# A change to a kernel

A Trainium2 kernel in Tile for eight cores. Each change is traced through the code before it is run; then its result is given, and at the end why.

## The inputs

From the reference program:

~~~python
D_MODEL = 1024
BATCH = 1
SEQ = 1024
DEPTH = 1
FOX_HEAD_DIM = 64
FOX_HEADS = (D_MODEL // 2) // FOX_HEAD_DIM
FOX_WIDTH = FOX_HEADS * FOX_HEAD_DIM
RET_HEAD_DIM = 128
RET_HEADS = (D_MODEL - FOX_WIDTH) // RET_HEAD_DIM
RET_WIDTH = RET_HEADS * RET_HEAD_DIM
MIX_WIDTH = FOX_WIDTH + RET_WIDTH
D_FF = 256 * int(math.ceil(8 * D_MODEL / 3 / 256))
CONV_WIDTH = 3
Q_BLOCK = 128
RET_CHUNK = 128
ROPE_BASE = 10000.0
LN_EPS = 1e-5
GN_EPS = 1e-6
ALPHA = (2 * DEPTH) ** 0.25
BETA = (8 * DEPTH) ** -0.25
IN_SIZES = [FOX_WIDTH, FOX_WIDTH, FOX_WIDTH, FOX_HEADS,
            RET_WIDTH, RET_WIDTH, RET_WIDTH, RET_WIDTH]
IN_COLS = sum(IN_SIZES)
IN_SPLITS = [int(v) for v in np.cumsum(IN_SIZES)[:-1]]
kernel_name = "fox_retnet_hymba_deepnorm_adaln_layer"
_drawn_inputs = setup_float32
def setup_float32(seed: int = 0) -> dict:
    key = jax.random.key(0)
    ks = jax.random.split(key, 16)
    f32 = jnp.float32
    x = jax.random.normal(ks[0], (BATCH, SEQ, D_MODEL), f32)
    c = jax.random.normal(ks[1], (BATCH, D_MODEL), f32)
    w_ada = jax.random.normal(ks[2], (DEPTH, D_MODEL, 6 * D_MODEL), f32) * D_MODEL ** -0.5
    b_ada = 0.01 * jax.random.normal(ks[3], (DEPTH, 6 * D_MODEL), f32)
    col_scale = np.ones((IN_COLS,), np.float32)
    fv0 = 2 * FOX_WIDTH
    col_scale[fv0:fv0 + FOX_WIDTH] = BETA
    rv0 = 3 * FOX_WIDTH + FOX_HEADS + 2 * RET_WIDTH
    col_scale[rv0:rv0 + RET_WIDTH] = BETA
    w_in = (jax.random.normal(ks[4], (DEPTH, D_MODEL, IN_COLS), f32)
            * D_MODEL ** -0.5 * jnp.asarray(col_scale))
    b_f = 2.0 + 0.1 * jax.random.normal(ks[5], (DEPTH, FOX_HEADS), f32)
    w_out = jax.random.normal(ks[6], (DEPTH, MIX_WIDTH, D_MODEL), f32) * MIX_WIDTH ** -0.5 * BETA
    ln1_g = 1.0 + 0.02 * jax.random.normal(ks[7], (DEPTH, D_MODEL), f32)
    ln1_b = 0.02 * jax.random.normal(ks[8], (DEPTH, D_MODEL), f32)
    w_up = jax.random.normal(ks[9], (DEPTH, D_MODEL, 2 * D_FF), f32) * D_MODEL ** -0.5 * BETA
    conv_w = jax.random.normal(ks[10], (DEPTH, CONV_WIDTH, 2 * D_FF), f32) * CONV_WIDTH ** -0.5
    conv_b = 0.02 * jax.random.normal(ks[11], (DEPTH, 2 * D_FF), f32)
    w_down = jax.random.normal(ks[12], (DEPTH, D_FF, D_MODEL), f32) * D_FF ** -0.5 * BETA
    ln2_g = 1.0 + 0.02 * jax.random.normal(ks[13], (DEPTH, D_MODEL), f32)
    ln2_b = 0.02 * jax.random.normal(ks[14], (DEPTH, D_MODEL), f32)
    return {"x": x, "c": c, "w_ada": w_ada, "b_ada": b_ada, "w_in": w_in,
            "b_f": b_f, "w_out": w_out, "ln1_g": ln1_g, "ln1_b": ln1_b,
            "w_up": w_up, "conv_w": conv_w, "conv_b": conv_b, "w_down": w_down,
            "ln2_g": ln2_g, "ln2_b": ln2_b}
def setup_float32(seed=0):
    import zlib
    import numpy as np
    out = dict(_drawn_inputs(seed))
    spreads = {}
    factors = {'b_ada': 8.0,
     'b_f': 64.0,
     'ln1_g': 7.872,
     'ln1_b': 8.283,
     'conv_b': 8.0,
     'ln2_g': 7.517,
     'ln2_b': 7.871}
    for name, (base, spread) in spreads.items():
        noise = np.random.default_rng([zlib.crc32(name.encode()), seed]).standard_normal(out[name].shape)
        drawn = base * np.exp(spread * noise) if base else spread * noise
        out[name] = __import__('jax').numpy.asarray(drawn.astype(out[name].dtype))
    for name, factor in factors.items():
        out[name] = (out[name] * factor).astype(out[name].dtype)
    return out
def setup_inputs():
    return {k: jnp.asarray(v).astype(jnp.bfloat16) for k, v in setup_float32(0).items()}
~~~

## The kernel

This version passes the check below.

~~~python
import math
import numpy as np
import ml_dtypes
import concourse.bass as bass
from concourse import mybir
from concourse.kernels.custom_comms.mesh import tile_mesh_alltoall_device
from concourse.kernels.custom_comms.operand import get_peer_info
from concourse.libnrt import ArmIdentity
P = 128
BF = mybir.dt.bfloat16
F32 = mybir.dt.float32
ACTF = mybir.ActivationFunctionType
ALU = mybir.AluOpType
AX = mybir.AxisListType
GROUPS = [list(range(8))]
ALPHA = 2.0 ** 0.25
D = 1024
DFF = 2816
NT = 22
GATE = 9
WARM0 = 8
WARM1 = 6
WARM2 = 6
WARM3 = 6
def input_shard_spec():
    return {}
def _const_tables():
    bf = ml_dtypes.bfloat16
    p = np.arange(P)
    ident = np.eye(P, dtype=np.float32)
    causal_kq = (p[:, None] <= p[None, :]).astype(np.float32)
    neg_qk = np.where(p[None, :] > p[:, None], -1e30, 0.0).astype(np.float32)
    neg_kq = np.where(p[:, None] > p[None, :], -1e30, 0.0).astype(np.float32)
    cb = np.concatenate([ident, causal_kq, neg_qk, neg_kq], axis=1).astype(bf)
    pos = np.arange(1024, dtype=np.float64)
    inv = 10000.0 ** (-np.arange(0, 128, 2, dtype=np.float64) / 128)
    ang = pos[:, None] * inv[None, :]
    c, s = np.cos(ang), np.sin(ang)
    tabs = []
    for h in range(4):
        lg = np.log1p(-np.exp2(-5.0 - h))
        gq = np.exp(pos * lg)[:, None]
        gk = np.exp(-pos * lg)[:, None] * 128.0 ** -0.5
        t = np.stack([c * gq, c * gk, s * gq, s * gk], axis=1)
        t = t.reshape(8, P, 4, 64).transpose(1, 0, 2, 3)
        tabs.append(t)
    tabs = np.stack(tabs, axis=0)
    tabs = tabs.reshape(4, P, 2, 4 * 4 * 64).transpose(0, 2, 1, 3).reshape(8 * P, 4 * 4 * 64).astype(bf)
    flag = np.ones((8, P, 4), np.float32)
    flag[0, :, 0] = 0.0
    flag[0::2, :, 1] = 0.0
    flag[1::2, :, 2] = 0.0
    return cb, tabs, flag.reshape(8 * P, 4)
def kernel(tc, ins, outs):
    nc = tc.nc
    cb_np, tabs_np, flag_np = _const_tables()
    cb_d = nc.inline_tensor(cb_np, name="cb_d")
    tabs_d = nc.inline_tensor(tabs_np, name="tabs_d")
    flag_d = nc.inline_tensor(flag_np, name="flag_d")
    x_d = ins["x"][0]
    win = ins["w_in"][0].rearrange("(k p) n -> p k n", p=P)
    wada = ins["w_ada"][0].rearrange("(p k) n -> p k n", k=8)
    wout_d = ins["w_out"][0]
    wup_d = ins["w_up"][0].rearrange("(k p) n -> p k n", p=P)
    wdn_d = ins["w_down"][0].rearrange("(t p) n -> p t n", p=P)
    out_d = outs[0][0]
    sp = nc.sync
    g = nc.gpsimd
    v = nc.vector
    act = nc.scalar
    pe = nc.tensor
    perm = tc.alloc_tile_pool(name="perm", bufs=1)
    pB = tc.alloc_tile_pool(name="pB", bufs=1)
    psB = tc.alloc_tile_pool(name="psB", bufs=1, space=bass.MemoryType.PSUM)
    def small(shape, name, dt=F32, pool=None):
        return (pool or pB).tile(shape, dt, name=name)
    def ps(shape, dt=F32):
        return psB.tile(shape, dt, name="g", tag="g", bufs=6)
    def sync_dep(a, b):
        tc.add_manual_dep(a.ins, b.ins.name,
                          mybir.DependencyInfo(mybir.DependencyClass.Sync, mybir.DependencyReason.DATA),
                          reason="order")
    def order_dep(a, b):
        tc.add_manual_dep(a.ins, b.ins.name,
                          mybir.DependencyInfo(mybir.DependencyClass.NoSync, mybir.DependencyReason.DATA),
                          reason="order")
    act.preload_act_table_set("natural_log_exp_and_others")
    vA = pB.tile([48, P], BF, name="vA")
    g.dma_start(out=vA[:], in_=ins["b_ada"][0].rearrange("(a b) -> a b", b=P))
    bfall = pB.tile([P, 8], BF, name="bfall")
    g.dma_start(out=bfall[:], in_=ins["b_f"][0:1, :].partition_broadcast(P))
    cT = pB.tile([P, 8], BF, name="cT")
    sp.dma_start(out=cT[:], in_=ins["c"][0].rearrange("(p k) -> p k", k=8))
    cb = perm.tile([P, 4, P], BF, name="cb")
    xv = x_d.rearrange("(b p) d -> p b d", p=P)
    xt = pB.tile([P, 8, D], BF, name="xt")
    for b in range(2):
        sp.dma_start(out=xt[:, b, :], in_=xv[:, b, :])
    pid = nc.sync.partition_id()
    head = pid // 2
    pid_pe = nc.tensor.partition_id()
    pid_a = nc.scalar.partition_id()
    pid_v = nc.vector.partition_id()
    warm = perm.tile([P, 512], BF, name="warm")
    g.memset(warm[:], 0.0)
    def warmup(pool, n, tag="g", bufs=6):
        t_ = pool.tile([P, 512], F32, name="wm", tag=tag, bufs=bufs)
        for _ in range(n):
            pe.matmul(t_[:], lhsT=warm[:, 0:128], rhs=warm[:], start=True, stop=True)
    wa1 = pB.tile([P, 8, 256], BF, name="wa1", tag="wa1")
    sp.dma_start(out=wa1[:], in_=wada[:, :, bass.ds(pid * 256, 256)])
    sp.dma_start(out=cb[:], in_=cb_d[:].rearrange("p (a b) -> p a b", a=4))
    ident, caus, negqk, negkq = (cb[:, i, :] for i in range(4))
    chain = []
    DEPTH = 3
    EARLY = 3
    def pre(out, in_, depth=DEPTH, **kw):
        i = sp.dma_start(out=out, in_=in_, **kw)
        if len(chain) >= depth:
            sync_dep(i, chain[-depth])
        chain.append(i)
        return i
    flag = perm.tile([P, 4], F32, name="flag")
    sp.dma_start(out=flag[:], in_=flag_d[bass.ds(pid * 128, 128), :])
    for b in range(2, 4):
        pre(xt[:, b, :], xv[:, b, :], depth=EARLY)
    wqk = pB.tile([P, 8, 128], BF, name="wqk")
    pre(wqk[:, :, 0:64], win[:, :, bass.ds(pid * 64, 64)], depth=EARLY)
    pre(wqk[:, :, 64:128], win[:, :, bass.ds(512 + pid * 64, 64)], depth=EARLY)
    wrA = pB.tile([P, 8, 65], BF, name="wrA")
    pre(wrA[:, :, 0:64], win[:, :, bass.ds(1024 + pid * 64, 64)], depth=EARLY)
    pre(wrA[:, :, 64:65], win[:, :, bass.ds(1536 + pid, 1)], allow_slow_non_contiguous=True)
    for b in range(4, 8):
        pre(xt[:, b, :], xv[:, b, :])
    wrB = pB.tile([P, 8, 512], BF, name="wrB")
    for j, c0 in enumerate((2056, 2568, 1544, 3080)):
        pre(wrB[:, :, 128 * j:128 * j + 128], win[:, :, bass.ds(c0 + head * 128, 128)])
    tabs = pB.tile([P, 4, 4, 64], BF, name="tabs")
    pre(tabs[:], tabs_d[bass.ds(pid * 128, 128), :].rearrange("p (b f e) -> p b f e", b=4, f=4))
    wa2 = pB.tile([P, 8, 512], BF, name="wa2")
    pre(wa2[:, 0:4, :], wada[:, 0:4, bass.ds(2048 + pid * 512, 512)])
    pre(wa2[:, 4:8, :], wada[:, 4:8, bass.ds(2048 + pid * 512, 512)])
    vD = pB.tile([60, P], BF, name="vD")
    g.dma_start(out=vD[0:44, :], in_=ins["conv_b"][0].rearrange("(a b) -> a b", b=P))
    g.dma_start(out=vD[44:52, :], in_=ins["ln1_g"][0].rearrange("(a b) -> a b", b=P))
    g.dma_start(out=vD[52:60, :], in_=ins["ln1_b"][0].rearrange("(a b) -> a b", b=P))
    vB = pB.tile([P, P], BF, name="vB")
    vC = pB.tile([4, P], BF, name="vC")
    cwr = ins["conv_w"][0].rearrange("i (t b) -> (i t) b", b=P)
    g.dma_start(out=vB[:], in_=cwr[0:128, :])
    g.dma_start(out=vC[:], in_=cwr[128:132, :])
    lrow = perm.tile([1, 2 * D], BF, name="lrow")
    g.dma_start(out=lrow[0:1, 0:D], in_=ins["ln2_g"][0:1, :])
    g.dma_start(out=lrow[0:1, D:2 * D], in_=ins["ln2_b"][0:1, :])
    xh = pB.tile([2, D], BF, name="xh")
    pre(xh[:], x_d[bass.ds(((pid + 7) % 8) * 128 + 126, 2), :])
    wo = perm.tile([P, 8, D], BF, name="wo", tag="wo")
    for r in range(4):
        pre(wo[:, 4 + r, :], wout_d[512 + 128 * r:640 + 128 * r, :])
    for r in range(8):
        pre(wo[16 * r:16 * r + 16, 0:4, :], wout_d[64 * r:64 * r + 64, :].rearrange("(a b) n -> b a n", a=4))
    wu = []
    wu_tiles = {}
    late = []
    def load_wu(j, pool, defer=False):
        ab = []
        for s in range(2):
            if j < 2:
                w = wuA[:, 2 * j + s, :, :]
            else:
                w = pool.tile([P, 8, 256], BF, name=f"wu{j}_{s}")[:]
            src = wup_d[:, :, DFF * s + 256 * j:DFF * s + 256 * j + 256]
            if defer:
                late.append((w, src))
            else:
                for kk in range(2):
                    pre(w[:, 4 * kk:4 * kk + 4, :], src[:, 4 * kk:4 * kk + 4, :])
            ab.append(w)
        wu.append(ab)
    wuA = perm.tile([P, 4, 8, 256], BF, name="wuA", tag="wuA")
    for j in range(9):
        load_wu(j, perm, defer=j >= GATE)
    e0 = small([P, 8], "e0")
    v.tensor_single_scalar(e0[:], cT[:], -80.0, ALU.max)
    act.activation(e0[:], e0[:], ACTF.Exp, scale=-1.0)
    v.tensor_scalar_add(e0[:], e0[:], 1.0)
    v.reciprocal(e0[:], e0[:])
    cs = small([P, 8], "cs", BF)
    v.tensor_tensor(cs[:], cT[:], e0[:], ALU.mult)
    warmup(psB, WARM0)
    pm = ps([P, 512])
    for j in range(2):
        for k in range(8):
            pe.matmul(pm[:, j:j + 1], lhsT=wa1[:, k, 128 * j:128 * j + 128], rhs=cs[:, k:k + 1],
                      start=k == 0, stop=k == 7)
    m1 = perm.tile([P, 2], F32, name="m1")
    v.tensor_copy(m1[:], pm[:, 0:2])
    M1 = perm.tile([P, 8, 2], F32, name="M1")
    with tc.collective(replica_groups=GROUPS, shared_outs=[M1[:]], sems=1) as cc:
        inc = cc.remote_dma_broadcast_einops(M1[:], m1[:], remote_sem=cc.sems[0], repeat="R p f -> S p R f")
        cc.wait_inc(cc.sems[0], inc, acquire=[M1[:]])
    bada = perm.tile([P, 48], F32, name="bada")
    pv = ps([P, 1024], BF)
    pe.transpose(pv[:, 0:48], vA[:], ident[0:48, 0:48])
    v.tensor_copy(bada[:], pv[:, 0:48])
    hTt = pB.tile([P, 8, 1024], BF, name="hT")
    hT = [hTt[:, :, 0:512], hTt[:, :, 512:1024]]
    def xT(h):
        pts = []
        for kk in range(4):
            pt = ps([P, 1024], BF)
            pts.append(pt)
        for b in range(4):
            for k in range(8):
                c0 = 512 * (k % 2) + 128 * b
                pe.transpose(pts[k // 2][:, c0:c0 + 128], xt[:, 4 * h + b, 128 * k:128 * k + 128], ident)
        return pts
    def xE(h, pts):
        ops = []
        for k in range(8):
            src = pts[k // 2][:, 512 * (k % 2):512 * (k % 2) + 512]
            if k in (0, 2, 3, 5, 6):
                ops.append(lambda k=k, src=src: v.tensor_scalar(hT[h][:, k, :], src, sc1[:, k:k + 1], sh1[:, k:k + 1],
                                                                op0=ALU.mult, op1=ALU.add))
            else:
                ops.append(lambda k=k, src=src: act.activation(hT[h][:, k, :], src, ACTF.Identity,
                                                               scale=sc1[:, k:k + 1], bias=sh1[:, k:k + 1]))
        return ops
    def run(*lists):
        for i in range(max(len(l) for l in lists)):
            for l in lists:
                if i < len(l):
                    l[i]()
    tc_man = tc.manual_schedule(engines={mybir.EngineType.PE, mybir.EngineType.Activation, mybir.EngineType.DVE,
                                        mybir.EngineType.Pool})
    tc_man.__enter__()
    pts0 = xT(0)
    warmup(psB, WARM1)
    M1f = M1[:].rearrange("p r j -> p (r j)")
    sh1 = small([P, 8], "sh1")
    v.tensor_tensor(sh1[:], M1f[:, 0:8], bada[:, 0:8], ALU.add)
    sc1 = small([P, 8], "sc1")
    v.scalar_tensor_tensor(sc1[:], M1f[:, 8:16], 1.0, bada[:, 8:16], ALU.add, ALU.add)
    def hblk(k, i):
        return hT[i // 4][:, k, 128 * (i % 4):128 * (i % 4) + 128]
    vfx = pB.tile([P, 8, 65], BF, name="vfx")
    g.memset(vfx[:, :, 64:65], 1.0)
    qA = pB.tile([P, 1024], BF, name="qA")
    kA = pB.tile([P, 1024], BF, name="kA")
    g.memset(qA[64:128, :], 0.0)
    g.memset(kA[64:128, :], 0.0)
    g.memset(qA[64:67, :], 1.0)
    g.memset(kA[96:98, :], 1.0)
    on8 = small([P, 8], "on8")
    g.memset(on8[:], 1.0)
    causf = small([P, P], "causf")
    g.tensor_copy(causf[:], caus)
    onesf = small([P, P], "onesf")
    g.memset(onesf[:], 1.0)
    gneps = small([P, 1], "gneps")
    g.memset(gneps[:], 1e-6)
    lneps = perm.tile([P, 1], F32, name="lneps")
    g.memset(lneps[:], 1e-5)
    sendF = perm.tile([64, 8, 130], BF, name="sendF")
    sendR = perm.tile([P, 8, 130], BF, name="sendR")
    recvF = perm.tile([P, 4, 130], BF, name="recvF")
    recvR = perm.tile([P, 4, 2, 130], BF, name="recvR", tag="recvR")
    g.memset(sendF[:, 0, 0:2], 0.0)
    g.memset(sendR[:, 0, 0:2], 0.0)
    ones = perm.tile([P, P], BF, name="ones")
    g.memset(ones[:], 1.0 / D)
    onesb = perm.tile([P, P], BF, name="onesb")
    g.memset(onesb[:], 1.0)
    zf = small([P, 8], "zf")
    bff = small([P, 8], "bff")
    v.tensor_copy(bff[:], bfall[:])
    bfo = small([P, 1], "bfo")
    held = {}
    def rowA_mm(i):
        pa = held["a", i] = ps([P, 4, 128])
        for ii in range(4):
            for k in range(8):
                pe.matmul(pa[:, ii, 0:65], lhsT=hblk(k, i + ii), rhs=wrA[:, k, :], start=k == 0, stop=k == 7)
    def rowA_ev(i):
        pa = held["a", i]
        act.copy(vfx[:, i:i + 4, 0:64], pa[:, :, 0:64])
        v.tensor_scalar(zf[:, i:i + 4].unsqueeze(2), pa[:, :, 64:65], bfo[:], None, op0=ALU.add)
    def qk_mm(h):
        pq = held["qk", h] = ps([P, 512])
        for k in range(8):
            pe.matmul(pq[:], lhsT=wqk[:, k, :], rhs=hT[h][:, k, :], start=k == 0, stop=k == 7)
    def qk_ev(h):
        pq = held["qk", h]
        act.activation(qA[0:64, 512 * h:512 * h + 512], pq[0:64, :], ACTF.Copy, scale=0.125)
        v.tensor_copy(kA[0:64, 512 * h:512 * h + 512], pq[64:128, :])
    mixF = pB.tile([P, 8, 64], BF, name="mixF", tag="wa1")
    mixR = pB.tile([P, 4, P], BF, name="mixR")
    negm = small([P, 8], "negm")
    negp = small([P, 4, 2], "negp")
    mspl = pB.tile([P, 8, 2], BF, name="mspl")
    vrow = pB.tile([P, 4, 128], BF, name="vrow")
    psR = psB.tile([P, 512], F32, name="R")
    mv = pB.tile([P, 4, 2], F32, name="mv")
    rg = pB.tile([P, 4, P], F32, name="rg")
    Rall = perm.tile([P, 8, P], BF, name="Rall")
    Rt = perm.tile([P, P], BF, name="Rt")
    Rf = pB.tile([P, P], BF, name="Rf")
    kTs = pB.tile([P, 4, P], BF, name="kTs")
    qTs = pB.tile([P, 4, P], BF, name="qTs")
    kr = pB.tile([P, 4, 2, 64], BF, name="kr")
    qr = pB.tile([P, 4, 2, 64], BF, name="qr")
    own0 = (pid_pe % 2) * 512
    def rowB_half(j, part, ii):
        if ii == 0:
            held["b", j, part] = ps([P, 2, 256])
        pb = held["b", j, part]
        for k in range(8):
            pe.matmul(pb[:, ii, :], lhsT=hTt[:, k, bass.ds(own0 + 128 * (2 * j + ii), 128)],
                      rhs=wrB[:, k, 256 * part:256 * part + 256], start=k == 0, stop=k == 7)
    def rowB_ev(j, part):
        pb = held["b", j, part]
        a = slice(2 * j, 2 * j + 2)
        raw = held["raw", j, part] = pB.tile([P, 2, 2, 64], BF, name="raw", tag="raw", bufs=3)
        act.copy(raw[:].rearrange("p a b c -> p a (b c)"), pb[:, :, 0:128])
        if part:
            v.tensor_single_scalar(rg[:, a, :], pb[:, :, 128:256], -40.0, ALU.max)
        else:
            act.copy(vrow[:, a, :], pb[:, :, 128:256])
    def rope(j, part):
        raw = held["raw", j, part]
        a = slice(2 * j, 2 * j + 2)
        cosb = tabs[:, a, 1 - part, :].unsqueeze(2).to_broadcast([P, 2, 2, 64])
        sinb = tabs[:, a, 3 - part, :].unsqueeze(2).to_broadcast([P, 2, 2, 64])
        t1 = pB.tile([P, 2, 2, 64], BF, name="t1", tag="t1", bufs=2)
        t2 = pB.tile([P, 2, 2, 64], BF, name="t2", tag="t2", bufs=2)
        rr = qr if part else kr
        return [lambda: v.tensor_tensor(t1[:], raw[:], cosb, ALU.mult),
                lambda: v.tensor_tensor(t2[:], raw[:], sinb, ALU.mult),
                lambda: v.tensor_tensor(rr[:, a, 0, :], t1[:, :, 0, :], t2[:, :, 1, :], ALU.subtract),
                lambda: v.tensor_tensor(rr[:, a, 1, :], t1[:, :, 1, :], t2[:, :, 0, :], ALU.add)]
    def retT(part):
        ptr = ps([P, 1024], BF)
        for i in range(4):
            pe.transpose(ptr[:, 128 * i:128 * i + 128], (qr if part else kr)[:, i, :, :].rearrange("p a b -> p (a b)"),
                         ident)
        act.copy((qTs if part else kTs)[:].rearrange("p a b -> p (a b)"), ptr[:, 0:512])
    sms = {}
    Rbs = {}
    def retR(i):
        pe.matmul(psR[:, 0:128], lhsT=kr[:, i, :, :].rearrange("p a b -> p (a b)"), rhs=vrow[:, i, :],
                  start=i == 0, stop=True, skip_group_check=True)
        if i < 3:
            Rbs[i + 1] = pB.tile([P, P], BF, name="Rb", tag="Rb", bufs=3)
            act.copy(Rbs[i + 1][:], psR[:, 0:128])
        else:
            act.copy(Rt[:], psR[:, 0:128])
            with tc.collective(replica_groups=GROUPS, shared_outs=[Rall[:]], sems=1) as cc:
                inc = cc.remote_dma_broadcast_einops(Rall[:], Rt[:], remote_sem=cc.sems[0],
                                                     repeat="R p f -> S p R f")
                cc.wait_inc(cc.sems[0], inc, acquire=[Rall[:]])
    sm = pB.tile([P, 4, P], BF, name="sm")
    def retS(j):
        pst = ps([P, 512])
        for ii in range(2):
            i = 2 * j + ii
            pe.matmul(pst[:, 128 * ii:128 * ii + 128], lhsT=kTs[:, i, :], rhs=qTs[:, i, :], start=True, stop=True)
        v.tensor_tensor(sm[:, 2 * j:2 * j + 2, :], pst[:, 0:256].rearrange("p (a b) -> p a b", a=2),
                        caus.unsqueeze(1).to_broadcast([P, 2, P]), ALU.mult)
    def retF():
        act.activation(Rf[:], Rall[:, bass.ds((pid_a + 7) % 8, 1), :].rearrange("p a b -> p (a b)"), ACTF.Copy,
                       scale=flag[:, 1:2])
    rsd = small([P, 4], "rsd")
    sgt = pB.tile([P, 4, P], F32, name="sgt")
    def retO_mm(j):
        po = held["o", j] = ps([P, 512])
        for ii in range(2):
            i = 2 * j + ii
            pi = po[:, 128 * ii:128 * ii + 128]
            pe.matmul(pi, lhsT=sm[:, i, :], rhs=vrow[:, i, :], start=True, stop=False)
            if i:
                pe.matmul(pi, lhsT=qTs[:, i, :], rhs=Rbs[i][:], start=False, stop=False)
            pe.matmul(pi, lhsT=qTs[:, i, :], rhs=Rf[:], start=False, stop=True)
    def retO_st(j):
        po = held["o", j]
        for ii in range(2):
            bs = held["bs", ii] = pB.tile([P, 6], F32, name="bs", tag="bs", bufs=4)
            v.bn_stats(bs[:], po[:, 128 * ii:128 * ii + 128])
        for ii in range(2):
            v.bn_aggr(mv[:, 2 * j + ii, :], held["bs", ii][:])
        a = slice(2 * j, 2 * j + 2)
        act.activation(rsd[:, a], mv[:, a, 1], ACTF.Ln, bias=gneps[:])
        act.activation(rsd[:, a], rsd[:, a], ACTF.Exp, scale=-0.5)
    def retO_fin(j):
        po = held["o", j]
        a = slice(2 * j, 2 * j + 2)
        for ii in range(2):
            i = 2 * j + ii
            v.tensor_scalar(sgt[:, i, :], po[:, 128 * ii:128 * ii + 128], mv[:, i, 0:1], rsd[:, i:i + 1],
                            op0=ALU.subtract, op1=ALU.mult)
        v.tensor_tensor(mixR[:, a, :], sgt[:, a, :], rg[:, a, :], ALU.mult)
    def mixRT():
        ptm = ps([P, 1024], BF)
        for ii in range(4):
            pe.transpose(ptm[:, 128 * ii:128 * ii + 128], mixR[:, ii, :], ident)
        pm4 = ptm[:, 0:512].rearrange("p (a b) -> p a b", a=4)
        v.tensor_scalar(sendR[:, 0:4, 2:130], pm4, flag[:, 2:3], None, op0=ALU.mult)
        v.tensor_scalar(sendR[:, 4:8, 2:130], pm4, flag[:, 1:2], None, op0=ALU.mult)
        v.tensor_scalar(sendR[:, 1:5, 0:2], pm4[:, :, 126:128], flag[:, 2:3], None, op0=ALU.mult)
        v.tensor_scalar(sendR[:, 5:8, 0:2], pm4[:, 0:3, 126:128], flag[:, 1:2], None, op0=ALU.mult)
        tile_mesh_alltoall_device(tc, recvR[:].rearrange("p a b f -> p (a b) f"), sendR[:], replica_groups=GROUPS)
    def p1_mm(i):
        n = 128 * (i + 1)
        lq = qA[0:67, 128 * i:128 * i + 128]
        held["p", i] = []
        for c0 in range(0, n, 512):
            c1 = min(c0 + 512, n)
            s1 = ps([P, 512])
            last = c1 == n
            pe.matmul(s1[:, 0:c1 - c0], lhsT=lq, rhs=kA[0:67, c0:c1], start=True, stop=not last)
            if last:
                pe.matmul(s1[:, c1 - c0 - 128:c1 - c0], lhsT=ident, rhs=negqk, start=False, stop=True)
            held["p", i].append((s1, c0, c1))
    def p1_red(i):
        for s1, c0, c1 in held["p", i]:
            dst = negm[:, i:i + 1] if i < 4 else negp[:, i - 4, c0 // 512:c0 // 512 + 1]
            v.tensor_reduce(dst, s1[:, 0:c1 - c0], AX.X, ALU.max, negate=True)
    def mr_split(gi):
        a = slice(4 * gi, 4 * gi + 4)
        if gi:
            v.tensor_tensor(negm[:, a], negp[:, :, 0], negp[:, :, 1], ALU.min)
        v.tensor_copy(mspl[:, a, 0], negm[:, a])
        v.tensor_tensor(mspl[:, a, 1], negm[:, a], mspl[:, a, 0], ALU.subtract)
    def mr_mm(gi):
        pmr = held["mr", gi] = ps([P, 1024], BF)
        for i in range(4):
            pe.transpose(pmr[0:2, 128 * i:128 * i + 128], mspl[:, 4 * gi + i, :], ident)
    def mr_ev(gi):
        v.tensor_copy(qA[96:98, 512 * gi:512 * gi + 512], held["mr", gi][0:2, 0:512])
    fpt = [{}, {}]
    fpo = {}
    def fs(gi, j):
        q0 = max(512 * gi, 128 * j)
        n = 512 * gi + 512 - q0
        st = ps([P, 512])
        diag = j >= 4 * gi
        pe.matmul(st[:, 0:n], lhsT=kA[0:98, 128 * j:128 * j + 128], rhs=qA[0:98, q0:q0 + n],
                  start=True, stop=not diag)
        if diag:
            pe.matmul(st[:, 0:128], lhsT=ident, rhs=negkq, start=False, stop=True)
        pt = pB.tile([P, 512], BF, name="pt", tag="pt", bufs=10)
        act.activation(pt[:, 0:n], st[:, 0:n], ACTF.Exp)
        fpt[gi][j] = (pt, q0)
    def pvb(gi, ii):
        if ii == 0:
            fpo[gi] = psB.tile([P, 4, 128], F32, name="O", tag="O")
        po = fpo[gi]
        i = 4 * gi + ii
        for j in range(i + 1):
            pt, q0 = fpt[gi][j]
            pe.matmul(po[:, ii, 0:65], lhsT=pt[:, 128 * i - q0:128 * i - q0 + 128], rhs=vfx[:, j, :],
                      start=j == 0, stop=j == i)
    def fnorm(gi):
        po = fpo[gi]
        rc = pB.tile([P, 4], F32, name="rc", tag="rc", bufs=2)
        v.reciprocal(rc[:], po[:, :, 64])
        v.tensor_tensor(mixF[:, 4 * gi:4 * gi + 4, :], po[:, :, 0:64],
                        rc[:].unsqueeze(2).to_broadcast([P, 4, 64]), ALU.mult)
    last = []
    def mixT(gi):
        ptm = ps([P, 1024], BF)
        for ii in range(4):
            pe.transpose(ptm[0:64, 128 * ii:128 * ii + 128], mixF[:, 4 * gi + ii, :], ident)
        pm4 = ptm[0:64, 0:512].rearrange("p (a b) -> p a b", a=4)
        last.append(v.tensor_copy(sendF[:, 4 * gi:4 * gi + 4, 2:130], pm4))
        m = 4 if gi == 0 else 3
        act.copy(sendF[:, 4 * gi + 1:4 * gi + 1 + m, 0:2], pm4[:, 0:m, 126:128])
    spl = pB.tile([P, 8, 3], BF, name="spl")
    lf = small([P, 8], "lf")
    lfs = {}
    def lf_a(h, between=()):
        n = 4 * h + 4
        a = slice(4 * h, n)
        az = small([P, 4], f"az{h}")
        v.scalar_tensor_tensor(az[:], zf[:, a], -1.0, zf[:, a], ALU.mult, ALU.max)
        act.activation(az[:], az[:], ACTF.Exp, scale=-1.0)
        act.activation(az[:], az[:], ACTF.Ln, bias=1.0)
        for f in between:
            f()
        v.scalar_tensor_tensor(lf[:, a], zf[:, a], 0.0, az[:], ALU.min, ALU.subtract)
        lfi = small([P, n], f"lfi{h}")
        v.tensor_tensor_scan(lfi[:], on8[:, 0:n], lf[:, 0:n], 0.0, ALU.mult, ALU.add)
        v.tensor_tensor(lfi[:], lfi[:], lf[:, 0:n], ALU.subtract)
        lfs[h] = lfi
    def lf_b_mm(h):
        a = slice(4 * h, 4 * h + 4)
        pc = held["pc", h] = ps([P, 512])
        pe.matmul(pc[:, 0:4], lhsT=causf[:], rhs=lf[:, a], start=True, stop=False)
        pe.matmul(pc[:, 0:4], lhsT=onesf[:], rhs=lfs[h][:, a], start=False, stop=True)
    def lf_b_ops(h):
        a = slice(4 * h, 4 * h + 4)
        pc = held["pc", h]
        r0 = small([P, 4], f"r0{h}")
        r1 = small([P, 4], f"r1{h}")
        return [lambda: v.tensor_scalar_mul(r0[:], pc[:, 0:4], -1.0),
                lambda: v.tensor_copy(spl[:, a, 0], r0[:]),
                lambda: v.tensor_tensor(r1[:], r0[:], spl[:, a, 0], ALU.subtract),
                lambda: v.tensor_copy(spl[:, a, 1], r1[:]),
                lambda: v.tensor_tensor(spl[:, a, 2], r1[:], spl[:, a, 1], ALU.subtract)]
    def lf_c_mm(h):
        pcr = held["pcr", h] = ps([P, 1024], BF)
        for j in range(4):
            pe.transpose(pcr[0:3, 128 * j:128 * j + 128], spl[:, 4 * h + j, :], ident)
    def lf_c_ev(h):
        v.tensor_copy(kA[64:67, 512 * h:512 * h + 512], held["pcr", h][0:3, 0:512])
    eg = pB.tile([P, 4, P], F32, name="eg")
    def warmR(n):
        for _ in range(n):
            pe.matmul(psR[:], lhsT=warm[:, 0:128], rhs=warm[:], start=True, stop=True, skip_group_check=True)
    def silu_a(j):
        a = slice(2 * j, 2 * j + 2)
        act.activation(eg[:, a, :], rg[:, a, :], ACTF.Exp, scale=-1.0)
        act.activation(eg[:, a, :], eg[:, a, :], ACTF.Ln, bias=1.0)
        act.activation(eg[:, a, :], eg[:, a, :], ACTF.Exp, scale=-1.0)
    def silu_b(j):
        a = slice(2 * j, 2 * j + 2)
        v.tensor_tensor(rg[:, a, :], rg[:, a, :], eg[:, a, :], ALU.mult)
    m2 = perm.tile([P, 4], F32, name="m2")
    M2 = perm.tile([P, 8, 4], F32, name="M2")
    MB = perm.tile([P, 32], F32, name="MB")
    VD = perm.tile([P, 60], F32, name="VD")
    CW = perm.tile([P, 132], F32, name="CW")
    cbias, l1g, l1b = VD[:, 0:44], VD[:, 44:52], VD[:, 52:60]
    g1c = MB[:, 0:8]
    ga2 = perm.tile([P, 8], F32, name="ga2")
    gb2 = perm.tile([P, 8], F32, name="gb2")
    ga2f = perm.tile([P, 8], F32, name="ga2f")
    gb2f = perm.tile([P, 8], F32, name="gb2f")
    xaT = perm.tile([P, 8, 130], F32, name="xaT")
    def mod2(part, st={}):
        if part == 0:
            st["p"] = ps([P, 512])
        for j in range(2 * part, 2 * part + 2):
            for k in range(8):
                pe.matmul(st["p"][:, j:j + 1], lhsT=wa2[:, k, 128 * j:128 * j + 128], rhs=cs[:, k:k + 1],
                          start=k == 0, stop=k == 7)
        if part == 1:
            v.tensor_copy(m2[:], st["p"][:, 0:4])
            with tc.collective(replica_groups=GROUPS, shared_outs=[M2[:]], sems=1) as cc:
                inc = cc.remote_dma_broadcast_einops(M2[:], m2[:], remote_sem=cc.sems[0],
                                                     repeat="R p f -> S p R f")
                cc.wait_inc(cc.sems[0], inc, acquire=[M2[:]])
    def vecs():
        pv = ps([P, 1024], BF)
        pe.transpose(pv[:, 0:60], vD[:], ident[0:60, 0:60])
        pe.transpose(pv[:, 128:256], vB[:], ident)
        pe.transpose(pv[:, 256:260], vC[:], ident[0:4, 0:4])
        v.tensor_copy(VD[:], pv[:, 0:60])
        v.tensor_copy(CW[:], pv[:, 128:260])
    def mod2_post():
        v.tensor_tensor(MB[:], M2[:].rearrange("p r j -> p (r j)"), bada[:, 16:48], ALU.add)
        v.scalar_tensor_tensor(ga2[:], MB[:, 16:24], 1.0, l1g, ALU.add, ALU.mult)
        v.scalar_tensor_tensor(gb2[:], MB[:, 16:24], 1.0, l1b, ALU.add, ALU.mult)
        v.tensor_tensor(gb2[:], gb2[:], MB[:, 8:16], ALU.add)
        v.tensor_scalar_mul(ga2f[:], ga2[:], flag[:, 0:1])
        v.tensor_scalar_mul(gb2f[:], gb2[:], flag[:, 0:1])
    def xaT_f():
        pxo = ps([P, 1024], BF)
        for k in range(8):
            pe.transpose(pxo[:, 128 * k:128 * k + 128], xt[:, bass.ds(pid_pe, 1), 128 * k:128 * k + 128].rearrange("p a b -> p (a b)"), ident)
        act.activation(xaT[:, :, 2:130], pxo[:].rearrange("p (a b) -> p a b", a=8), ACTF.Copy, scale=ALPHA)
        pxh = ps([P, 1024], BF)
        for k in range(8):
            pe.transpose(pxh[:, 2 * k:2 * k + 2], xh[:, 128 * k:128 * k + 128], ident[0:2, 0:2])
        act.activation(xaT[:, :, 0:2], pxh[:, 0:16].rearrange("p (a b) -> p a b", a=8), ACTF.Copy, scale=ALPHA)
    run(xE(0, pts0))
    v.tensor_copy(bfo[:], bff[:, bass.ds(pid_v, 1)])
    qk_mm(0)
    rowA_mm(0)
    qk_ev(0)
    rowA_ev(0)
    pts1 = xT(1)
    lf_a(0)
    lf_b_mm(0)
    run(xE(1, pts1), lf_b_ops(0))
    qk_mm(1)
    lf_c_mm(0)
    rowA_mm(4)
    lf_c_ev(0)
    qk_ev(1)
    p1_mm(0)
    p1_mm(1)
    rowA_ev(4)
    lf_a(1, [lambda: p1_red(0), lambda: p1_red(1)])
    rowB_half(0, 0, 0)
    rowB_half(0, 0, 1)
    lf_b_mm(1)
    p1_mm(2)
    p1_mm(3)
    rowB_ev(0, 0)
    xaT_f()
    run(lf_b_ops(1), [lambda: p1_red(2), lambda: p1_red(3)] + rope(0, 0))
    rowB_half(1, 0, 0)
    mr_split(0)
    mod2(0)
    lf_c_mm(1)
    mr_mm(0)
    rowB_half(1, 0, 1)
    lf_c_ev(1)
    mr_ev(0)
    rowB_ev(1, 0)
    run(rope(1, 0))
    retR(0)
    p1_mm(4)
    fs(0, 0)
    retR(1)
    p1_red(4)
    rowB_half(0, 1, 0)
    retR(2)
    fs(0, 1)
    p1_mm(5)
    p1_red(5)
    rowB_half(0, 1, 1)
    retR(3)
    fs(0, 2)
    fs(0, 3)
    rowB_ev(0, 1)
    silu_a(0)
    p1_mm(6)
    p1_red(6)
    retT(0)
    rowB_half(1, 1, 0)
    run(rope(0, 1))
    p1_mm(7)
    p1_red(7)
    rowB_half(1, 1, 1)
    rowB_ev(1, 1)
    silu_a(1)
    pvb(0, 0)
    pvb(0, 1)
    mr_split(1)
    run(rope(1, 1))
    pvb(0, 2)
    pvb(0, 3)
    mod2(1)
    warmR(2)
    mr_mm(1)
    mr_ev(1)
    warmR(2)
    retF()
    fs(1, 0)
    fs(1, 1)
    retT(1)
    fs(1, 2)
    fs(1, 3)
    fnorm(0)
    silu_b(0)
    retS(0)
    retS(1)
    fs(1, 4)
    fs(1, 5)
    mixT(0)
    retO_mm(0)
    retO_mm(1)
    fs(1, 6)
    fs(1, 7)
    silu_b(1)
    retO_st(0)
    retO_st(1)
    retO_fin(0)
    retO_fin(1)
    pvb(1, 0)
    pvb(1, 1)
    pvb(1, 2)
    pvb(1, 3)
    fnorm(1)
    mixRT()
    mixT(1)
    vecs()
    mod2_post()
    with tc.collective(replica_groups=GROUPS, shared_outs=[recvF[:]], sems=1, stream="fox") as cc:
        inc = cc.remote_dma_broadcast_einops(recvF[:], sendF[:], remote_sem=cc.sems[0],
                                             rearrange="R (a b) S f -> S (R b) a f", sizes={"a": 4, "b": 16})
        cc.wait_inc(cc.sems[0], inc, acquire=[recvF[:]])
    psB.release()
    pB.release()
    pD = tc.alloc_tile_pool(name="pD", bufs=1, reuse_waits="tile")
    psD = tc.alloc_tile_pool(name="psD", bufs=1, space=bass.MemoryType.PSUM, reuse_waits="tile")
    def bcast(out, mms, eng, i):
        pg = psD.tile([P, 512], F32, name="pg", tag=f"y{i % 2}")
        for c, (lhsT, rhs) in mms:
            pe.matmul(pg[:, c], lhsT=lhsT, rhs=rhs, start=True, stop=True)
        eng(out, pg[:])
    lnb2 = []
    for j in range(2):
        t_ = pD.tile([P, D], BF, name=f"ln2_{j}")
        for hf in range(2):
            bcast(t_[:, 512 * hf:512 * hf + 512],
                  [(slice(0, 512), (onesb[0:1, :], lrow[0:1, D * j + 512 * hf:D * j + 512 * hf + 512]))],
                  act.copy if hf else v.tensor_copy, hf)
        lnb2.append(t_)
    lng, lnb = lnb2
    g2c = pD.tile([P, 8], BF, name="g2c")
    v.tensor_copy(g2c[:], MB[:, 24:32])
    g2b = pD.tile([P, D], F32, name="g2b")
    for hf in range(2):
        bcast(g2b[:, 512 * hf:512 * hf + 512],
              [(slice(128 * q, 128 * q + 128), (g2c[:, 4 * hf + q:4 * hf + q + 1].to_broadcast([P, P]), ident))
               for q in range(4)], act.copy, hf)
    wmt = psD.tile([P, 512], F32, name="wmt", tag="y0")
    for _ in range(WARM2):
        pe.matmul(wmt[:], lhsT=warm[:, 0:128], rhs=warm[:], start=True, stop=True)
    tc_man.__exit__(None, None, None)
    zT = pD.tile([P, 8, 130], BF, name="zT")
    zq = pD.tile([P, 8, 130], BF, name="zq")
    pst = psD.tile([P, 2, 256], F32, name="pst", tag="st")
    pst2 = psD.tile([P, 512], F32, name="pst2", tag="y2")
    first_mm = []
    pe_last = [None]
    mixS = pD.tile([P, 4, 130], BF, name="mixS")
    v.tensor_tensor(mixS[:], recvR[:, :, 0, :], recvR[:, :, 1, :], ALU.add)
    pzs = [psD.tile([P, 2, 256], F32, name="pz", tag="u", bufs=4) for _ in range(4)]
    for dt in range(8):
        for s in range(4):
            pe.matmul(pzs[dt // 2][:, dt % 2, 0:130], lhsT=wo[:, 4 + s, 128 * dt:128 * dt + 128],
                      rhs=mixS[:, s, :], start=dt % 2 == 0 and s == 0, stop=False, skip_group_check=True)
    def oproj(dt):
        pz = pzs[dt // 2][:, dt % 2, 0:130]
        for s in range(4):
            m = pe.matmul(pz, lhsT=wo[:, s, 128 * dt:128 * dt + 128], rhs=recvF[:, s, :], start=False, stop=s == 3,
                          skip_group_check=True)
            first_mm.append(m)
        v.scalar_tensor_tensor(zT[:, dt, :], pz, g1c[:, dt:dt + 1], xaT[:, dt, :], ALU.mult, ALU.add)
        act.square(zq[:, dt, :], zT[:, dt, :])
    def stat(dt):
        pe.matmul(pst[:, 0, 0:130], lhsT=ones[:], rhs=zT[:, dt, :], start=dt == 0, stop=dt == 7)
        pe_last[0] = pe.matmul(pst2[:, 0:130], lhsT=ones[:], rhs=zq[:, dt, :], start=dt == 0, stop=dt == 7)
    for dt in range(8):
        oproj(dt)
        if dt >= 2:
            stat(dt - 2)
    stat(6)
    stat(7)
    last_stat = [pe_last[0]]
    load_wu(9, pD, defer=True)
    load_wu(10, pD, defer=True)
    gate = [0]
    def late_load(out, in_):
        h_ = out.shape[1] // 2
        for q in range(2):
            pre(out[:, h_ * q:h_ * q + h_, :], in_[:, h_ * q:h_ * q + h_, :])
    for w, src in late:
        late_load(w, src)
    wd = []
    for j in range(11):
        w = pD.tile([P, 2, D], BF, name=f"wd{j}")
        late_load(w[:], wdn_d[:, 2 * j:2 * j + 2, :])
        wd.append(w)
    man2 = tc.manual_schedule(engines={mybir.EngineType.Activation, mybir.EngineType.DVE})
    man2.__enter__()
    mu = pD.tile([P, 130], BF, name="mu")
    var = pD.tile([P, 130], F32, name="var")
    act.square(var[:], pst[:, 0, 0:130])
    v.tensor_copy(mu[:], pst[:, 0, 0:130])
    v.tensor_tensor(var[:], pst2[:, 0:130], var[:], ALU.subtract)
    v.tensor_single_scalar(var[:], var[:], 0.0, ALU.max)
    act.activation(var[:], var[:], ACTF.Ln, bias=lneps[:])
    rstd = pD.tile([P, 130], BF, name="rstd")
    act.activation(rstd[:], var[:], ACTF.Exp, scale=-0.5)
    tT = pD.tile([P, 8, 130], BF, name="tT")
    hh = pD.tile([P, 8, 2], BF, name="hh")
    h2 = pD.tile([P, 8, 130], BF, name="h2")
    x1T = pD.tile([P, 8, 128], BF, name="x1T")
    v.tensor_tensor(tT[:], zT[:], mu[:].unsqueeze(1).to_broadcast([P, 8, 130]), ALU.subtract)
    v.tensor_tensor(hh[:], tT[:, :, 0:2], ga2f[:].unsqueeze(2).to_broadcast([P, 8, 2]), ALU.mult)
    v.tensor_tensor(hh[:], hh[:], rstd[:, 0:2].unsqueeze(1).to_broadcast([P, 8, 2]), ALU.mult)
    v.tensor_tensor(h2[:, :, 0:2], hh[:], gb2f[:].unsqueeze(2).to_broadcast([P, 8, 2]), ALU.add)
    for q in range(4):
        a = slice(2 * q, 2 * q + 2)
        v.tensor_tensor(tT[:, a, 2:130], tT[:, a, 2:130], rstd[:, 2:130].unsqueeze(1).to_broadcast([P, 2, 128]),
                        ALU.mult)
        d0, d1 = 2 * q, 2 * q + 1
        v.tensor_scalar(h2[:, d0, 2:130], tT[:, d0, 2:130], ga2[:, d0:d0 + 1], gb2[:, d0:d0 + 1],
                        op0=ALU.mult, op1=ALU.add)
        act.activation(h2[:, d1, 2:130], tT[:, d1, 2:130], ACTF.Identity, scale=ga2[:, d1:d1 + 1],
                       bias=gb2[:, d1:d1 + 1])
    act.preload_act_table_set("gelu_and_others")
    for dt in range(8):
        v.tensor_scalar(x1T[:, dt, :], tT[:, dt, 2:130], l1g[:, dt:dt + 1], l1b[:, dt:dt + 1],
                        op0=ALU.mult, op1=ALU.add)
    man2.__exit__(None, None, None)
    wmt2 = psD.tile([P, 512], F32, name="wmt2", tag="y0")
    for _ in range(WARM3):
        w_ = pe.matmul(wmt2[:], lhsT=warm[:, 0:128], rhs=warm[:], start=True, stop=True)
        order_dep(w_, last_stat[0])
    py = [psD.tile([P, 512], F32, name="py0", tag="y0"),
          psD.tile([P, 256], F32, name="py1", tag="y1"),
          psD.tile([P, 256], F32, name="py2", tag="y2")]
    ycol = [(0, 512), (512, 768), (768, 1024)]
    gT = pD.tile([P, NT, 128], BF, name="gT")
    def up_mm(pu, t, ks):
        for s in range(2):
            for k in ks:
                pe.matmul(pu[s], lhsT=wu[t // 2][s][:, k, 128 * (t % 2):128 * (t % 2) + 128], rhs=h2[:, k, :],
                          start=k == 0, stop=k == 7)
    y1_last = [None]
    def up_post(pu, t):
        ys = []
        for s in range(2):
            c = NT * s + t
            y1 = pD.tile([P, 128], F32, name=f"y1{s}", tag=f"y1{s}", bufs=2)
            y1_last[0] = act.activation(y1[:], pu[s][:, 2:130], ACTF.Identity, scale=CW[:, 88 + c:89 + c],
                           bias=cbias[:, c:c + 1])
            y2 = pD.tile([P, 128], F32, name=f"y2{s}", tag=f"y2{s}", bufs=2)
            v.scalar_tensor_tensor(y2[:], pu[s][:, 1:129], CW[:, 44 + c:45 + c], y1[:], ALU.mult, ALU.add)
            y3 = pD.tile([P, 128], F32, name=f"y3{s}", tag=f"y3{s}", bufs=2)
            v.scalar_tensor_tensor(y3[:], pu[s][:, 0:128], CW[:, c:c + 1], y2[:], ALU.mult, ALU.add)
            ys.append(y3)
        return ys
    def up_fin(ys, t):
        ga = pD.tile([P, 128], F32, name="ga", tag="ga", bufs=2)
        act.activation(ga[:], ys[0][:], ACTF.Gelu)
        g.tensor_tensor(gT[:, t, :], ga[:], ys[1][:], ALU.mult)
    def new_pu():
        t_ = psD.tile([P, 2, 256], F32, name="u2", tag="u", bufs=4)
        return [t_[:, 0, 0:130], t_[:, 1, 0:130]]
    def down(t, c):
        c0, c1 = ycol[c]
        pe.matmul(py[c][:], lhsT=gT[:, t, :], rhs=wd[t // 2][:, t % 2, c0:c1], start=t == 0, stop=t == NT - 1)
    zx = perm.tile([P, 2, D], F32, name="zx", tag="wo")
    z2, xr = zx[:, 0, :], zx[:, 1, :]
    bst = pD.tile([P, 4, 6], F32, name="bst")
    def zchunk(c):
        c0, c1 = ycol[c]
        a = slice(c0, c1)
        v.tensor_tensor(z2[:, a], py[c][:], g2b[:, a], ALU.mult)
        v.tensor_tensor(z2[:, a], z2[:, a], xr[:, a], ALU.add)
        for q in range(c0 // 256, c1 // 256):
            v.bn_stats(bst[:, q, :], z2[:, 256 * q:256 * q + 256])
    PRE = 2
    pus = [[psD.tile([P, 512], F32, name="u1", tag="u", bufs=4)[:, 0:130] for _ in range(2)] for _ in range(PRE)]
    for k in range(8):
        for t in range(PRE):
            up_mm(pus[t], t, [k])
    for t in range(PRE):
        up_fin(up_post(pus[t], t), t)
    LAG = 8
    for t in range(PRE, NT):
        pu = new_pu()
        up_mm(pu, t, range(8))
        up_fin(up_post(pu, t), t)
        if t >= LAG:
            down(t - LAG, 0)
        if t == 5:
            ptx = psD.tile([P, 1024], BF, name="tx", tag="st")
            for dt in range(8):
                pe.transpose(ptx[:, 128 * dt:128 * dt + 128], x1T[:, dt, :], ident)
            xc = act.activation(xr, ptx[:], ACTF.Copy, scale=ALPHA)
            order_dep(xc, y1_last[0])
    for t in range(NT - LAG, NT):
        down(t, 0)
    act.preload_act_table_set("natural_log_exp_and_others")
    zchunk(0)
    for c in (1, 2):
        for t in range(NT):
            down(t, c)
        zchunk(c)
    mv2 = pD.tile([P, 2], F32, name="mv2")
    v.bn_aggr(mv2[:], bst[:])
    rs2 = pD.tile([P, 1], F32, name="rs2")
    act.activation(rs2[:], mv2[:, 1:2], ACTF.Ln, bias=lneps[:])
    act.activation(rs2[:], rs2[:], ACTF.Exp, scale=-0.5)
    og = perm.tile([P, D], BF, name="og", tag="recvR")
    for hf in range(2):
        a = slice(512 * hf, 512 * hf + 512)
        v.scalar_tensor_tensor(z2[:, a], z2[:, a], mv2[:, 0:1], lng[:, a], ALU.subtract, ALU.mult)
        v.scalar_tensor_tensor(og[:, a], z2[:, a], rs2[:], lnb[:, a], ALU.mult, ALU.add)
    allo = perm.tile([P, 8, D], BF, name="allo", tag="wuA")
    g.memset(allo[:], 0.0)
    phys = {(a.node_id_4, a.logical): a.pa for a in (ArmIdentity(k, n=512) for k in range(512))}
    with tc.collective(replica_groups=GROUPS, shared_outs=[allo[:]], sems=1) as cc:
        for arm in tc.SwitchCoreId([mybir.EngineType.Pool]):
            rank = arm.logical % 8
            root = phys[arm.node_id_4, arm.logical - rank]
            if rank:
                peer = get_peer_info(arm.pa, root)
                cc.remote_dma(allo[:, rank, :], og[:], remote_sem=cc.sems[0], pid=peer.peer_pid,
                              routing_id=peer.peer_routing_id, dma_engine_mask=peer.peer_dma_mask)
            else:
                total = 0
                for r in range(1, 8):
                    src = phys[arm.node_id_4, arm.logical + r]
                    total += bin(get_peer_info(src, root).peer_dma_mask).count("1")
                cc.wait_entry_barrier(synchronizes=[allo[:]])
                cc.wait_inc(cc.sems[0], total, acquire=[allo[:]])
    sp.dma_start(out=out_d[0:128, :], in_=og[:])
    sp.dma_start(out=out_d[128:1024, :].rearrange("(r p) d -> p r d", p=P), in_=allo[:, 1:8, :])
    psD.release()
    pD.release()
    perm.release()
~~~

## The check

Each version is built for the chip and then run in the instruction-level simulator with its race detector on. The run must end, and the outputs must be finite and agree with the reference within bounds. A version can fail by a data race, a semaphore race, a deadlock, NaN or inf, wrong values, a read of memory that it has not written, or a refusal by the build. The simulator fills memory that was never written with NaN and refuses most reads of bytes that still belong to an earlier tile. Tile gives a tile its slot at its first write; tiles of one tag take their slots in the order in which the code first writes them, while other ready work may be reordered; a deadlock over slots is found when the kernel is built. The race detector takes semaphore waits and drains, with what follows from them, as order. Queue order serves between TensorE's matmuls and transposes, except in the row-tile case below; on another engine it does not order a compute instruction's write after an earlier compute instruction's read, whatever the distance. It also counts as data races, when nothing orders them, two engines on one PSUM bank and 32-partition quadrant, reads included; two matmuls from different row tiles of one tiling mode into one bank and quadrant; and two Pool instructions in which different Q7 cores both read or both write the same 16 partitions, the cores being counted from each operand's start partition. A wait on an engine's compute instruction covers its earlier compute instructions. Most reads of SBUF or PSUM bytes last written under another tensor's name are refused, padding included.

## Change 1, to the kernel above

~~~diff
--- before.py
+++ after.py
@@ -875,7 +875,6 @@
         v.scalar_tensor_tensor(z2[:, a], z2[:, a], mv2[:, 0:1], lng[:, a], ALU.subtract, ALU.mult)
         v.scalar_tensor_tensor(og[:, a], z2[:, a], rs2[:], lnb[:, a], ALU.mult, ALU.add)
     allo = perm.tile([P, 8, D], BF, name="allo", tag="wuA")
-    g.memset(allo[:], 0.0)
     phys = {(a.node_id_4, a.logical): a.pa for a in (ArmIdentity(k, n=512) for k in range(512))}
     with tc.collective(replica_groups=GROUPS, shared_outs=[allo[:]], sems=1) as cc:
         for arm in tc.SwitchCoreId([mybir.EngineType.Pool]):
~~~

### Trace

1. The diff has one hunk with one removed line, `g.memset(allo[:], 0.0)`. It was a Pool write over the whole of `allo`, `[P, 8, D]` bf16, which is 8 × 1024 × 2 = 16384 bytes per partition. The buffer is in pool `perm`, tag `wuA`. No PSUM bank, named semaphore, shape or index changes. The collective and both output DMAs remain as they were.

2. Who held the slot before? `wuA = perm.tile([P, 4, 8, 256], BF, name="wuA", tag="wuA")` has 4 × 8 × 256 × 2 = 16384 bytes per partition, the same size as `allo`. `perm` has `bufs=1`, so `allo` takes exactly those bytes. `load_wu` fills them for j = 0 and 1 through `pre(w[:, 4 * kk:4 * kk + 4, :], ...)`: `w = wuA[:, 2 * j + s, :, :]` covers indices 0, 1, 2, 3. Every byte of the slot therefore carries up-projection weights written under the name `wuA`, on all eight cores. `up_mm` reads them for t = 0 to 3.

3. Does the tile still get a slot without the memset? `M1`, `Rall`, `M2` and `recvF` are named in `shared_outs` and have no local engine write before their collectives. `allo` is named the same way in `shared_outs=[allo[:]]`, so a collective can introduce a tile in this code. Nothing printed shows a cycle: `wuA`'s readers are matmuls well before `og`. How the builder treats a shared output over a reused slot is not printed, and no deadlock or refusal follows from the visible lines.

4. Is a peer's write into the root's slot ordered after the root's matmul reads of `wuA`? Formerly the memset carried that local ordering. Now it depends on the collective's ready signal. The code that builds the ready signal is left out, so this remains a possible race and not a shown one.

5. Writers on rank 0. The arm waits with `cc.wait_inc(cc.sems[0], total, acquire=[allo[:]])`. Peers r = 1 to 7 each run `cc.remote_dma(allo[:, rank, :], og[:], ...)`. The first trip fills `allo[:, 1, :]`, a middle one `allo[:, 4, :]`, the last `allo[:, 7, :]`. `total` sums the set bits of the seven masks, so the wait covers all seven. The later read is `allo[:, 1:8, :]`, exactly those indices. Index 0 is unwritten now, but rank 0 does not read it. Rank 0 closes for contents.

6. Writers on rank 1. The arm takes `if rank:` and issues `cc.remote_dma(allo[:, rank, :], og[:], ...)`, whose `pid` and `routing_id` come from `get_peer_info(arm.pa, root)`. The destination is the root's memory, not its own. Does any other core write into rank 1's `allo`? The only `remote_dma` has `root` as its peer, where `root = phys[arm.node_id_4, arm.logical - rank]`, the group's rank 0. So no. Ranks 4 and 7 come out the same: nothing remote arrives in their `allo`.

7. Does a non-root core read its `allo`? The line `sp.dma_start(out=out_d[128:1024, :].rearrange("(r p) d -> p r d", p=P), in_=allo[:, 1:8, :])` lies after the `for arm in tc.SwitchCoreId(...)` block, outside any rank test, so every core executes it. On ranks 1 to 7 it reads 7 × 2048 = 14336 bytes per partition, offsets 2048 to 16383 of the slot. With the memset, those bytes were zeros under the name `allo`. Without it, their last writer is `pre(...)` into `wuA`, indices 0 to 3. The check refuses most reads of bytes last written under another tensor's name.

8. Could the declaration `shared_outs` count as a write of the bytes? It states which memory peers may write; it stores nothing in a non-root core. The non-root arm also has no `wait_inc` that acquires `allo`. Nothing closes the suspicion of step 7.

9. Neighbours: `og` uses tag `recvR`, is fully written by two `v.scalar_tensor_tensor` halves, and its output DMA and remote sends are untouched. The Pool engine loses one instruction; its earlier `g.tensor_tensor(gT...)` products do not depend on it.

10. Ranking: the stale read of step 7 is certain on seven of eight cores on every schedule. The root race of step 4 is only possible and rests on unseen code. The stale bytes are finite weights, so NaN is not the expected sign. The forecast is a refusal at the final output DMA on a non-root core, for reading bytes that still belong to `wuA`.

Verdict before the run: it reads memory that it has not written, or goes out of bounds (chance of passing: 6 in 100).

### Result

The version read memory that it had not written, or went out of bounds.

~~~text
concourse.bass_interp.WorkerFailure: Worker process crashed during simulation: 6 (exit code 1)
Worker 6 raised RuntimeError: Attempt to read data for sbuf tensor allo_2085 (id: 326) accessed memory that's potentially conflicting with
- wuA_177 (line 180, id: 25)
~~~

## Why change 1 failed

Another version passed the same check. Against the failing version:

~~~diff
--- before.py
+++ after.py
@@ -877,7 +877,7 @@
     allo = perm.tile([P, 8, D], BF, name="allo", tag="wuA")
     phys = {(a.node_id_4, a.logical): a.pa for a in (ArmIdentity(k, n=512) for k in range(512))}
     with tc.collective(replica_groups=GROUPS, shared_outs=[allo[:]], sems=1) as cc:
-        for arm in tc.SwitchCoreId([mybir.EngineType.Pool]):
+        for arm in tc.SwitchCoreId([mybir.EngineType.Pool, mybir.EngineType.SP]):
             rank = arm.logical % 8
             root = phys[arm.node_id_4, arm.logical - rank]
             if rank:
@@ -890,9 +890,9 @@
                     src = phys[arm.node_id_4, arm.logical + r]
                     total += bin(get_peer_info(src, root).peer_dma_mask).count("1")
                 cc.wait_entry_barrier(synchronizes=[allo[:]])
+                sp.dma_start(out=out_d[0:128, :], in_=og[:])
                 cc.wait_inc(cc.sems[0], total, acquire=[allo[:]])
-    sp.dma_start(out=out_d[0:128, :], in_=og[:])
-    sp.dma_start(out=out_d[128:1024, :].rearrange("(r p) d -> p r d", p=P), in_=allo[:, 1:8, :])
+                sp.dma_start(out=out_d[128:1024, :].rearrange("(r p) d -> p r d", p=P), in_=allo[:, 1:8, :])
     psD.release()
     pD.release()
     perm.release()
~~~

The message names worker 6 reading `allo` bytes that still conflict with `wuA`. `allo` has tag `wuA` in `perm` with `bufs=1`, so both occupy the same 16384 bytes per partition. `load_wu` fills all four `wuA` indices with weights. The removed `g.memset(allo[:], 0.0)` was the only write of `allo` on a non-root core: the only `remote_dma` targets `root`, and `shared_outs` stores nothing. Yet the DMA with `in_=allo[:, 1:8, :]` stands after the arm loop, so every core runs it. The deciding rule is the check's: most reads of bytes last written under another tensor's name are refused, this DMA's read among them. In the passing kernel the memset gave those cores zeros under `allo`'s own name.

The repair moves both output DMAs into the `else` arm, adding SP to `SwitchCoreId` so that SP takes the same arm. Only rank 0 then reads `allo`, after all seven peers' increments through `acquire=[allo[:]]`. This cures the fault, since the unwritten read is gone.

On a chip ranks 1 to 7 would copy old weights into their own `out_d` rows 128 to 1023, where zeros went before; not run. In the passing version those cores write no output at all, so those rows are evidently not needed, and rank 0's data is the same. The objection is likely the checker's alone.

The trace in hindsight. The forecast was right. Step 7 decided it: the DMA after the arm loop reads `allo[:, 1:8, :]` on seven cores with no write under that name. The numbers recount: 16384 bytes for the slot, 14336 read, offsets 2048 to 16383. One wording in step 5 is false: `cc.wait_inc` does not make the arm wait. It only declares the count, and the later DMA that reads `allo` is what waits for it; the step's conclusion for rank 0 stands. Step 4 rested on the left-out ready-signal code; the failing run stopped on the read and does not settle it, but the repaired version, still without the memset, passed, so the check raises no race there. That pass also closes step 3's doubt about slot allocation without a local write.

To carry over. When a fill of a gathered buffer in a reused slot is removed, list for each rank who writes it and who reads it; a read placed after a per-rank switch runs on the ranks that receive nothing too.
